# A change to a kernel

A Trainium2 kernel in raw Bass. Each change is traced through the code before it is run; then its result is given, and at the end why.

## The inputs

From the reference program:

~~~python
D_MODEL = 1024
BATCH = 1
SEQ = 1024
DEPTH = 1
DEC_BATCH = 8
DEC_SEQ = 8
PAST_LEN = 1024
PAGE_SIZE = 128
N_HEADS = 16
HEAD_DIM = 64
N_KV_HEADS = 4
GQA_GROUP = N_HEADS // N_KV_HEADS
WINDOW = 128
ATTN_BLOCK = WINDOW
Q_DIM = N_HEADS * HEAD_DIM
KV_DIM = N_KV_HEADS * HEAD_DIM
N_BUCKETS = 32
MAX_EXACT = N_BUCKETS // 2
MAX_DISTANCE = 128
D_CONV = D_MODEL
CONV_WIDTH = 31
N_GROUPS = 4
EXPERTS_PER_GROUP = 8
N_EXPERTS = N_GROUPS * EXPERTS_PER_GROUP
TOP_K = 2
D_EXPERT = 256
MOE_BLOCK = 128
EPS = 1e-6
IN_DIM = 2 * D_CONV + Q_DIM + 2 * KV_DIM + 2 * D_MODEL
SPLITS = [D_CONV, 2 * D_CONV, 2 * D_CONV + Q_DIM, 2 * D_CONV + Q_DIM + KV_DIM,
          2 * D_CONV + Q_DIM + 2 * KV_DIM, 2 * D_CONV + Q_DIM + 2 * KV_DIM + D_MODEL]
kernel_name = "hybrid_conformer_swa_hmoe_step"
_drawn_inputs = setup_inputs
def setup_inputs(seed: int = 0) -> dict:
    key = jax.random.key(seed)
    ks = jax.random.split(key, 28)
    def nrm(k, shape, scale):
        return jax.random.normal(k, shape, jnp.float32) * scale
    return {
        "x_prompt": nrm(ks[0], (BATCH, SEQ, D_MODEL), 1.0),
        "x_sample": nrm(ks[1], (DEC_BATCH, DEC_SEQ, D_MODEL), 1.0),
        "state_conv": nrm(ks[2], (DEC_BATCH, CONV_WIDTH - 1, D_CONV), 0.5),
        "cache_k": nrm(ks[3], (DEC_BATCH, WINDOW, N_KV_HEADS, HEAD_DIM), 1.0),
        "cache_v": nrm(ks[4], (DEC_BATCH, WINDOW, N_KV_HEADS, HEAD_DIM), 1.0),
        "norm_attn_g": 1.0 + nrm(ks[5], (D_MODEL,), 0.05),
        "w_in": nrm(ks[6], (D_MODEL, IN_DIM), D_MODEL ** -0.5),
        "q_norm_g": 1.0 + nrm(ks[7], (HEAD_DIM,), 0.05),
        "k_norm_g": 1.0 + nrm(ks[8], (HEAD_DIM,), 0.05),
        "rel_bias": nrm(ks[9], (N_BUCKETS, N_HEADS), 0.5),
        "attn_sinks": nrm(ks[10], (N_HEADS,), 0.5),
        "w_dw": nrm(ks[11], (CONV_WIDTH, D_CONV), CONV_WIDTH ** -0.5),
        "b_dw": nrm(ks[12], (D_CONV,), 0.02),
        "conv_ln_g": 1.0 + nrm(ks[13], (D_CONV,), 0.05),
        "conv_ln_b": nrm(ks[14], (D_CONV,), 0.02),
        "w_conv_out": nrm(ks[15], (D_CONV, D_MODEL), D_CONV ** -0.5),
        "b_conv_out": nrm(ks[16], (D_MODEL,), 0.02),
        "w_attn_out": nrm(ks[17], (Q_DIM, D_MODEL), Q_DIM ** -0.5),
        "w_out": nrm(ks[18], (D_MODEL, D_MODEL), D_MODEL ** -0.5),
        "norm_ffn_g": 1.0 + nrm(ks[19], (D_MODEL,), 0.05),
        "w_grp": nrm(ks[20], (D_MODEL, N_GROUPS), D_MODEL ** -0.5),
        "b_grp": nrm(ks[21], (N_GROUPS,), 0.01),
        "w_router": nrm(ks[22], (D_MODEL, N_EXPERTS), D_MODEL ** -0.5),
        "b_router": nrm(ks[23], (N_EXPERTS,), 0.01),
        "w_gate": nrm(ks[24], (N_EXPERTS, D_MODEL, D_EXPERT), D_MODEL ** -0.5),
        "w_up": nrm(ks[25], (N_EXPERTS, D_MODEL, D_EXPERT), D_MODEL ** -0.5),
        "w_down": nrm(ks[26], (N_EXPERTS, D_EXPERT, D_MODEL), D_EXPERT ** -0.5),
    }
def setup_inputs(seed=0):
    import zlib
    import numpy as np
    out = dict(_drawn_inputs(seed))
    spreads = {}
    factors = {'q_norm_g': 2.931,
     'attn_sinks': 7.774,
     'conv_ln_b': 3.376,
     'b_grp': 23.667,
     'b_router': 2.704}
    for name, (base, spread) in spreads.items():
        noise = np.random.default_rng([zlib.crc32(name.encode()), seed]).standard_normal(out[name].shape)
        drawn = base * np.exp(spread * noise) if base else spread * noise
        out[name] = jnp.asarray(drawn.astype(out[name].dtype))
    for name, factor in factors.items():
        out[name] = (out[name] * factor).astype(out[name].dtype)
    return out
~~~

## The kernel

This version passes the check below. Parts that the changes do not touch are left out, as marked.

~~~python
from contextlib import ExitStack
import numpy as np
import concourse.bass as bass
from concourse import mybir
F32 = mybir.dt.float32
F16 = mybir.dt.float16
I32 = mybir.dt.int32
U32 = mybir.dt.uint32
ALU = mybir.AluOpType
ACT = mybir.ActivationFunctionType
AX = mybir.AxisListType
ds = bass.ds
P = 128
D = 1024
KC = D // P
SEQ = 1024
NSEQ, DSEQ = 8, 8
T = SEQ + NSEQ * DSEQ
NT = SEQ // P
TT = NT + 1
TP = TT * P
THIRD = 364
TM = 3 * THIRD
TS = NSEQ * DSEQ
HS = TS // 2
SU = 8
HD, NH, NKV = 64, 16, 4
GQ = NH // NKV
# ... lines 29 to 32 left out
NB = 32
RW = 383
# ... lines 35 to 42 left out
NE = NG * EPG
DE = 256
BLK = 128
NOV = 16
NBLK = NE + 2 * NOV
NCOL = (T + BLK - 1) // BLK * NE + 1
RP = 8 + NE
EPS = 1e-6
NEG = -1.0e30
# ... lines 52 to 59 left out
def rows_on_partitions(ap, count, width):
    return bass.AP(tensor=ap.tensor, offset=ap.offset, ap=[[0, count], [1, width]])
def high_weights(g):
    return g.big[:, 0:KC * QKVW // 2].bitcast(F16).rearrange("p (k n) -> p k n", k=KC)
def attention_phase(nc, sem, g, A):
    with ExitStack() as c:
        def sb(name, shape, dt):
            return c.enter_context(nc.sbuf_tensor(name, shape, dt))
# ... lines 68 to 72 left out
        xg = lent_l[:, 0:2 * D].rearrange("p (a n) -> p a n", a=2)
# ... lines 74 to 77 left out
        rel = sb("a_rel", [NB, NH], F32)
        bucket = sb("a_bucket", [NB, RW], F32)
        mask = sb("a_mask", [NH, RW], F32)
        by_dist = sb("a_by_dist", [NH, RW], F32)
        bias = sb("a_bias", [P, NH, 2 * P], F32)
        nsink = sb("a_nsink", [P, NH], F32)
        gq = sb("a_gq", [P, 1], F32)
        gq64 = g.gq64
        gk = sb("a_gk", [P, HD], F32)
# ... lines 87 to 89 left out
        ms = sb("a_ms", [P, NH + NKV], F32)
        rs = sb("a_rs", [P, NH + NKV], F32)
# ... lines 92 to 111 left out
        psS = ps("a_psS", [P, 2, GQ, 2 * P], F32)
        psT = ps("a_psT", [P, KC, P], F32)
        psP = ps("a_psP", [P, 512], F32)
# ... lines 115 to 119 left out
        id_ld, gain_ld, half_done = sem("n_id_ld"), sem("n_gain_ld"), sem("n_half")
        x_ld = [sem("n_x_ld" + n) for n in "abcd"]
        w_ld = [sem("n_w_ld" + n) for n in "abcd"]
        w_high, w_low, sum_done, mean_done, rstd_done, xg_done, xT_done, x_high, xT_free = (
            sem("n_" + n) for n in ("w_high", "w_low", "sum", "mean", "rstd", "xg", "xT", "high", "xT_free"))
        cst_ld, msk_ld, gq_ld, gk_ld, snk_ld = sem("a_cst"), sem("a_msk"), sem("a_gq"), sem("a_gk"), sem("a_snk")
        dist_mm, dist_done, dist_st, bias_ld, sbias_ld, ssnk_ld = (
# ... lines 127 to 132 left out
        sq_done, ss_done, ms_done, rs_done = sem("a_sq"), sem("a_ss"), sem("a_ms"), sem("a_rs")
        qn_done, kn_done, k2_done = sem("a_qn"), sem("a_kn"), sem("a_k2")
# ... lines 135 to 157 left out
        def _(sp):
# ... lines 159 to 162 left out
            def load_w(k):
                if k > 3:
# ... lines 165 to 175 stand in the diff
            load_x(2)
# ... lines 177 to 182 stand in the diff
                load_x(k)
# ... lines 184 to 186 left out
            sp.wait_ge(kn_done, NT)
            sp.dma_start(A["ck_prompt"], kn[:, (NT - 1) % 2, :]).then_inc(out_st, 16)
            sp.dma_start(A["cv_prompt"], qkv[:, (NT - 1) % 2, D + KVW:QKVW]).then_inc(cv_st, 16)
# ... lines 190 to 201 left out
        def _(pool):
            def x_root(t):
# ... lines 204 to 218 stand in the diff
            for i0 in range(0, P, COPIES):
# ... lines 220 to 230 stand in the diff
            for b4 in range(4):
                for r in range(GQ):
                    row = (b4 * GQ + r) * DSEQ
                    for own, first, count in ((0, 0, WIN), (1, WIN + b4 * DSEQ, DSEQ)):
                        pool.dma_start(g.s_bias[row:row + DSEQ, :, first:first + count],
                                       bass.AP(tensor=A["dist_dram"].tensor, offset=r * RW + P - 1 + own * WIN,
                                               ap=[[NH * RW - 1, DSEQ], [GQ * RW, NKV], [1, count]])).then_inc(sbias_ld, 16)
                    pool.dma_start(g.s_nsink[row:row + DSEQ, :],
                                   bass.AP(tensor=A["attn_sinks"].tensor, offset=r,
                                           ap=[[0, DSEQ], [GQ, NKV]]),
# ... lines 241 to 246 left out
        def _(act):
            def x_squares(t):
                act.wait_ge(x_ld[t % 4], 16 * (t // 4 + 1))
                if t:
                    act.wait_ge(sum_done, t)
                act.activation(junk, x_in[:, t % 4], ACT.Square, accum_out=x_ss[:, t:t + 1]).then_inc(sum_done, 1)
            def w_cut(k):
                act.wait_ge(w_ld[k % 4], 16 * (k // 4 + 1))
                act.activation(w_h[:, k], w_in[k % 4], ACT.Copy, scale=S_W).then_inc(w_high, 1)
            def x_turned(t):
                act.wait_ge(xT_done, t + 1)
                act.activation(g.xnT_h[:, :, t * P:(t + 1) * P], psT[:], ACT.Copy, scale=S_X).then_inc(x_high, 1)
            def early_piece(t, nb):
                act.wait_ge(proj_done, 3 * t + nb + 1)
                act.activation(qkv[:, t, nb * 512:(nb + 1) * 512], early_banks[3 * t + nb], ACT.Copy,
                               scale=UNSCALE).then_inc(proj_free, 1)
# ... lines 263 to 274 left out
            def split_qkv(t):
                act.wait_ge(T_done, use_q(t) + 1)
                act.activation(qT_h[:], psT[:], ACT.Copy, scale=gq64[:, 0:1]).then_inc(T_high, 1)
                act.wait_ge(kT_done, t + 1)
                act.wait_ge(o_done, 4 * t)
                for half in range(2):
                    r = slice(half * HD, (half + 1) * HD)
                    dst = kz_h[r, ds(t % 2, 1), half].rearrange("p a k n -> p (a k) n")
                    act.activation(dst, psO[r], ACT.Copy, scale=S_X).then_inc(kv_high, 1)
                act.activation(slot(v_h, t), slot(qkv, t)[:, D + KVW:QKVW], ACT.Copy, scale=S_X).then_inc(kv_high, 1)
            def exps(t, grp, lo):
# ... lines 286 to 290 left out
                act.wait_ge(sk_done, n + 1)
# ... lines 292 to 327 stand in the diff
                    act.wait_ge(o_done, 4 * t + grp - 1)
                n = GQ if first else KC
                act.wait_ge(T_done, use_p(t, grp) + 1)
                act.activation(pT_h[:, grp % 2, 0:n], psT[:, 0:n], ACT.Copy, scale=S_X).then_inc(T_high, 1)
# ... lines 332 to 354 left out
            tile(NT - 1, last=True)
            turned(g.oT_h[:, :, (NT - 1) * P:NT * P], use_q(NT))
        @block.vector
# ... lines 358 to 365 stand in the diff
                dve.wait_ge(rstd_done, t + 1)
                dve.scalar_tensor_tensor(xg[:, t % 2], x_in[:, t % 4], x_rstd[:, t:t + 1], x_gain,
                                         op0=ALU.mult, op1=ALU.mult).then_inc(xg_done, 1)
            def w_rest(k):
                dve.wait_ge(w_high, k + 1)
                dve.scalar_tensor_tensor(w_l[:, k], w_in[k % 4], S_W, w_h[:, k], op0=ALU.mult,
                                         op1=ALU.subtract).then_inc(w_low, 1)
            def x_low(t):
                dve.wait_ge(x_high, t + 1)
                dve.scalar_tensor_tensor(g.xnT_l[:, :, t * P:(t + 1) * P], psT[:], S_X, g.xnT_h[:, :, t * P:(t + 1) * P],
                                         op0=ALU.mult, op1=ALU.subtract).then_inc(xT_free, 1)
# ... lines 377 to 432 left out
            def output(t, grp):
# ... lines 434 to 436 left out
                dve.scalar_tensor_tensor(o_n[:, grp * KVW:(grp + 1) * KVW].rearrange("p (r d) -> p r d", d=HD),
                                         psO[:, :, 0:HD], 1.0 / (S_X * S_X),
                                         rden[:, s].unsqueeze(2).to_broadcast([P, GQ, HD]), op0=ALU.mult,
                                         op1=ALU.mult).then_inc(o_norm, 1)
# ... lines 441 to 473 stand in the diff
            dve.wait_ge(xT_free, TT)
            dve.memset(g.oT_h[:, :, T:TP], 0.0).then_inc(setup_done, 1)
            dve.memset(g.oT_l[:, :, T:TP], 0.0).then_inc(setup_done, 1)
# ... lines 477 to 509 left out
            low_turned(g.oT_l[:, :, (NT - 1) * P:NT * P], g.oT_h[:, :, (NT - 1) * P:NT * P], use_q(NT))
            dve.wait_ge(kn_done, TT)
            dve.tensor_copy(g.v_s[:], qkv[:, NT % 2, D + KVW:QKVW]).then_inc(setup_done, 1)
# ... lines 513 to 522 stand in the diff
                    pe.wait_ge(xT_free, t)
# ... lines 524 to 532 stand in the diff
                                   (w_h[:, k, cols], w_l[:, k, cols]), k == 0, k == KC - 1)
                    if pair == 3:
                        last.then_inc(proj_done, 1)
            def half_piece(t, nb, half):
                if half == 0:
                    pe.wait_ge(proj_free, 3 * t + nb)
# ... lines 539 to 629 left out
                values(t, 3, first)
# ... lines 631 to 653 stand in the diff
            with pe.Fori(1, NT - 1) as t:
                tile(t)
            tile(NT - 1, last=True)
            pe.wait_ge(T_free, use_q(NT))
            pe.wait_ge(o_norm, 4 * NT)
# ... lines 659 to 663 left out
        def sb(name, shape, dt):
            return c.enter_context(nc.sbuf_tensor(name, shape, dt))
# ... lines 666 to 1431 left out
def ffn_phase(nc, sem, g, A):
    with ExitStack() as c:
        def sb(name, shape, dt):
            return c.enter_context(nc.sbuf_tensor(name, shape, dt))
# ... lines 1436 to 1439 left out
        W_GU, W_DN = KC * GU, 2 * D
        wo_h, wo_l = g.wo_h, g.wo_l
        xnT_f = g.xnT[:].rearrange("p a k n -> p (a k n)").bitcast(F32)
# ... lines 1443 to 1451 left out
        rest = W_GU + W_DN
        xg = xnT_f[:, rest:rest + 2 * D].rearrange("p (a n) -> p a n", a=2)
# ... lines 1454 to 1458 left out
        pairs = big_f[:, rest + 2 * D:rest + 2 * D + 2 * NBLK].rearrange("p (b a) -> p b a", a=2)
# ... lines 1460 to 1465 left out
        y_o = hn
# ... lines 1467 to 1476 left out
        oh = small[:, TT * RP:TT * RP + 8 * NE].rearrange("p (k t n) -> p k t n", k=2, n=NE)
# ... lines 1478 to 1480 left out
        r32 = hnT_f[:, 0:KC * RP].rearrange("p (k n) -> p k n", k=KC)
# ... lines 1482 to 1488 stand in the diff
        one = sb("r_one", [1, NE], F32)
        gmx = sb("r_gmx", [P, TT, 8], F32)
        gix = sb("r_gix", [P, TT, 8], U32)
# ... lines 1492 to 1499 left out
        both = sb("r_both", [P, TT, NE], F16)
        prior = sb("r_prior", [P, 2, NE], F16)
        prior_f = sb("r_prior_f", [P, NE], F32)
        rank = sb("r_rank", [P, 2, TT], F32)
        rank_i = sb("r_rank_i", [P, 2, TT], I32)
        level = sb("r_level", [P, 2, TT], I32)
# ... lines 1506 to 1511 stand in the diff
        late = gain[0:1, 7 * NE:7 * NE + 4 * NOV].rearrange("p (a n) -> p a n", a=4)
        cmp = hnT_f[0:1, 0:NOV * NE].rearrange("p (b n) -> p b n", b=NOV)
        psH = ps("o_psH", [P, 2, D], F32)
        psT = ps("o_psT", [P, KC, P], F32)
        psM = ps("o_psM", [P, 512], F32)
# ... lines 1517 to 1522 stand in the diff
        psY = psH[:, 1]
# ... lines 1524 to 1526 left out
        mm, h_done, sum_done, mean_done, rstd_done, hn_done, hn_st, h_st = (
            sem("o_" + n) for n in ("mm", "h", "sum", "mean", "rstd", "hn", "hn_st", "h_st"))
# ... lines 1529 to 1534 stand in the diff
        pairs_ld, late_ld, xg_zero, all_out = sem("e_pairs_ld"), sem("e_late_ld"), sem("e_xg_zero"), sem("e_all_out")
# ... lines 1536 to 1538 left out
        xg_ld = (sem("e_xg_ld0"), sem("e_xg_ld1"))
        y_st = (sem("e_y_st0"), sem("e_y_st1"))
        gu_high, gu_low = (sem("e_gu_high0"), sem("e_gu_high1")), (sem("e_gu_low0"), sem("e_gu_low1"))
        d_high, d_low = sem("e_d_high"), sem("e_d_low")
        xT_done, xT_high, xT_low, gu_mm, th_done, sg_done, hid_done = (
            sem("e_" + n) for n in ("xT", "xT_high", "xT_low", "gu_mm", "th", "sg", "hid"))
        hT_done, hT_high, hT_low, y_mm, y_out = (sem("e_" + n) for n in ("hT", "hT_high", "hT_low", "y_mm", "y_out"))
        idx_done, idx_y_done = sem("e_idx"), sem("e_idx_y")
        block = c.enter_context(nc.Block())
        halves = (slice(0, HK), slice(HK, KC))
        BATCHES = ((0, 4), (4, 7), (7, TT))
# ... lines 1550 to 1560 left out
        def rounds(eng):
            eng.wait_ge(ctl_done, 1)
            return eng.value_load(ctl[0:1, NBLK + NOV:NBLK + NOV + 1], min_val=6, max_val=6 + NOV // 2)
        @block.sync
        def _(sp):
# ... lines 1566 to 1573 left out
            def load_expert(b, f, used):
                for half in range(2):
                    if used:
                        sp.wait_ge(gu_low[half], used)
                    sp.dma_start(gu32[f][:, halves[half]], A[("w_gu0", "w_gu1")[half]][b].rearrange("p (k n) -> p k n", k=HK)
                                 ).then_inc(gu_ld[f][half], 16)
                if used:
                    sp.wait_ge(d_low, used)
                sp.dma_start(d32[f], A["w_dn"][b].rearrange("p (k n) -> p k n", k=2)).then_inc(d_ld[f], 16)
# ... lines 1583 to 1586 left out
            sp.dma_start(rb[:], rows_on_partitions(A["b_rt"], P, RP)).then_inc(rb_ld, 16)
            load_x(2)
            sp.dma_start(iota[:], A["c_iota"]).then_inc(iota_ld, 16)
            sp.dma_start(upper[:], A["c_upper"]).then_inc(upper_ld, 16)
            sp.dma_start(A["pair_dram"].rearrange("(p n) a -> p (n a)", p=P), A["c_unused"]).then_inc(unused_st, 16)
            load_expert(0, 0, 0)
            load_expert(1, 1, 0)
            for t in range(TT):
# ... lines 1595 to 1597 left out
                if t == 4:
                    load_expert(2, 0, 1)
                if t == 6:
# ... lines 1601 to 1619 stand in the diff
                e = sp.value_load(ctl[0:1, ds(b, 1)], min_val=0, max_val=NE - 1)
# ... lines 1621 to 1630 left out
            sp.wait_ge(y_st[0], 32 * few + 64)
            sp.sem_inc(all_out, 1)
            sp.wait_ge(y_st[1], 32 * few + 64)
            sp.sem_inc(all_out, 1)
        @block.gpsimd
        def _(pool):
            def root(t):
                pool.wait_ge(mean_done, t + 1)
                pool.wait_ge(hn_done, t)
                pool.tensor_tensor(rstd[:], ms[:], g.neg_half[:, 0:1], ALU.pow).then_inc(rstd_done, 1)
            def store_hn(t):
                pool.wait_ge(hn_done, t + 1)
                pool.wait_ge(hn_st, 16 * t)
                pool.dma_start(A["hn_dram"][t * P:(t + 1) * P, :], hn[:, t % 2]).then_inc(hn_st, 16)
            def scatter_pairs(n):
                pool.wait_ge(slots_done, n + 1)
                for t in range(*BATCHES[n]):
                    rows = P if t < NT else TS
                    for k in range(2):
# ... lines 1650 to 1671 stand in the diff
                                        out_offset=bass.IndirectOffsetOnAxis(ap=idx_y[:, p:p + 1], axis=0),
                                        in_=y_o[:, p], in_offset=None, compute_op=ALU.add,
                                        bounds_check=T - 1, oob_is_err=False).then_inc(y_st[p], 16)
            pool.iota(pair[:].bitcast(U32)[:, :, :, 0], [[0, 2], [P, TT]], base=0, channel_multiplier=1).then_inc(toks, 1)
            pool.wait_ge(toks, 1)
            pool.wait_ge(unused_st, 16)
            for t in range(TT):
                root(t)
                store_hn(t)
# ... lines 1681 to 1703 stand in the diff
                    gather(4 * v + 8 + q, q % 2, 2 * v + 4 + q // 2)
                    scatter(4 * v + 3 + q, (q + 1) % 2, 2 * v + (q + 3) // 2)
# ... lines 1706 to 1708 left out
        def _(act):
            def turned(t):
                act.wait_ge(T_done, t + 1)
                act.wait_ge(l_mm, t)
                act.activation(hnT_h, psT[:], ACT.Copy, scale=S_X).then_inc(T_high, 1)
            def squares(t):
                act.wait_ge(h_done, t + 1)
                act.wait_ge(mean_done, t)
                if t > 1:
                    act.wait_ge(hn_st, 16 * (t - 1))
# ... lines 1719 to 1734 left out
            def rows(b, p):
                act.wait_ge(xT_done, b + 1)
                act.activation(xT_h[:, p], psT[:], ACT.Copy, scale=S_X).then_inc(xT_high, 1)
# ... lines 1738 to 1745 left out
            def result(b, p, u, first=False):
# ... lines 1747 to 1749 left out
                act.activation(y_o[:, p], psY, ACT.Copy, scale=weight(b)).then_inc(y_out, 1)
            def body(b, i, v, u, first=False):
                p = i % 2
                gate(b, p)
                cut(staged(i + 2, v), p, 0)
                if not first or p:
                    result(b - 1, 1 - p, u if p else u - 1, first)
                rows(b + 2, p)
                hidden(b)
                cut(staged(i + 2, v), p, 1)
                if not first or p:
                    cut_down(staged(i + 1, v), 1 - p)
            act.wait_ge(r_ld, 16)
            act.activation(r_h[:], r32, ACT.Copy, scale=S_W).then_inc(r_cut, 1)
            for t in range(TT):
# ... lines 1765 to 1770 stand in the diff
                if t == 2:
# ... lines 1772 to 1780 left out
            turned(TT - 1)
# ... lines 1782 to 1789 stand in the diff
                    body(4 * v + i, i, v, 2 * v + i // 2)
            b, u = 4 * few + 6, 2 * few + 3
# ... lines 1792 to 1800 left out
        def _(dve):
            steps = []
            def done(ins):
                steps.append(1)
                ins.then_inc(step, 1)
                dve.wait_ge(step, len(steps))
# ... lines 1807 to 1862 left out
            def sum_before(n):
                b = BATCHES[n][0]
# ... lines 1865 to 1870 stand in the diff
                done(dve.tensor_reduce(den[:, 0, a:b], gex[:, a:b], AX.X, ALU.add))
                dve.wait_ge(eexp_out, n + 1)
                done(dve.scalar_tensor_tensor(den[:, 1, a:b], ratio[:, a:b], 1.0, den[:, 0, a:b], op0=ALU.add,
                                              op1=ALU.mult))
                done(dve.reciprocal(den[:, 2, a:b], den[:, 1, a:b]))
                dve.wait_ge(toks, 1)
                dve.tensor_scalar(pair[:, 0, a:b, 1], den[:, 2, a:b], 1.0 / (S_H * S_W), None, ALU.mult)
                done(dve.scalar_tensor_tensor(pair[:, 1, a:b, 1], den[:, 2, a:b], 1.0 / (S_H * S_W), ratio[:, a:b],
                                              op0=ALU.mult, op1=ALU.mult))
            def slots(n):
# ... lines 1881 to 1886 left out
                else:
                    for t in range(a, b):
                        o = t % 4
                        dve.tensor_tensor(picked[:, :, t - a], oh[:, :, o], psR[:, t].unsqueeze(1).to_broadcast([P, 2, NE]),
# ... lines 1891 to 1896 stand in the diff
                                              op0=ALU.mult, op1=ALU.add))
                dve.scalar_tensor_tensor(dest[:, :, a:b], rank[:, :, a:b], float(NCOL), base[:, :, a:b], op0=ALU.mult,
                                         op1=ALU.add).then_inc(slots_done, 1)
            def control():
                dve.wait_ge(rank_mm, len(BATCHES) + 1)
                dve.wait_ge(hn_done, TT)
                dve.wait_ge(l_mm, TT)
# ... lines 1904 to 1909 left out
                which = iota[0:1, 0:NOV]
# ... lines 1911 to 1917 stand in the diff
                done(dve.tensor_tensor(late[:, 1], which, late[:, 1], ALU.subtract))
# ... lines 1919 to 1925 stand in the diff
                done(dve.tensor_scalar(cnt_i[:, NE:NE + 1], cnt[:, 1, NE - 1:NE], 13.0, None, ALU.add))
                dve.tensor_scalar(ctl[:, NBLK + NOV:], cnt_i[:, NE:NE + 1], 1, None, ALU.arith_shift_right).then_inc(ctl_done, 1)
# ... lines 1928 to 1936 left out
            def rows(b, p):
                dve.wait_ge(xT_high, b + 1)
                dve.scalar_tensor_tensor(xT_l[:, p], psT[:], S_X, xT_h[:, p], op0=ALU.mult,
                                         op1=ALU.subtract).then_inc(xT_low, 1)
# ... lines 1941 to 1950 left out
            def body(b, i, first=False):
                p = i % 2
                gate(b, p)
                low(b + 2, staged(i + 2), p, 0)
                rows(b + 2, p)
                hidden(b)
                low(b + 2, staged(i + 2), p, 1)
                if not first:
                    low_down(b + 1, staged(i + 1), 1 - p)
# ... lines 1960 to 1965 left out
# ... lines 1966 to 1971 stand in the diff
# ... lines 1972 to 1987 left out
# ... lines 1988 to 2013 stand in the diff
            few = rounds(dve)
            with dve.Fori(0, few) as v:
# ... lines 2016 to 2024 left out
        def _(pe):
# ... lines 2026 to 2038 left out
            def route(t):
# ... lines 2040 to 2044 left out
                last.then_inc(l_mm, 1)
# ... lines 2046 to 2055 left out
            def totals():
                a, b = BATCHES[-1]
                pe.matmul(psC, ones[:], prior[:, 1], start=True, stop=False)
# ... lines 2059 to 2064 stand in the diff
                for k in range(KC):
                    last = pe.transpose(psT[:, k, :], xg[:, p, k * P:(k + 1) * P], g.ident[:])
                last.then_inc(xT_done, 1)
# ... lines 2068 to 2093 left out
            for t in range(TT):
# ... lines 2095 to 2100 left out
                    route(t - 2)
# ... lines 2102 to 2107 stand in the diff
                    turn_h(t - 1)
                quarter(t, 3)
            ranks(1)
# ... lines 2111 to 2118 stand in the diff
            turn(2, 0, 1)
# ... lines 2120 to 2124 left out
            few = rounds(pe)
# ... lines 2126 to 2140 left out
def program(nc, arrays, debug=None):
    A = dict(arrays)
    A["dist_dram"] = nc.dram_tensor("dist_dram", [COPIES * NH, RW], F32).ap()
    A["gates"] = nc.dram_tensor("gates", [2 * KC, P, TM], F32).ap()
    A["hn_dram"] = nc.dram_tensor("hn_dram", [TP, D], F32).ap()
    A["pair_dram"] = nc.dram_tensor("pair_dram", [P * NCOL, 2], F32).ap()
    g = OnChip()
    with ExitStack() as c:
        def sb(name, shape, dt, ctx=c):
            return ctx.enter_context(nc.sbuf_tensor(name, shape, dt))
        held = []
        def sem(name):
            held.append(nc.alloc_semaphore(name=name))
            return held[-1]
# ... lines 2155 to 2158 left out
        g.ident = sb("ident", [P, P], F32)
        g.neg_half = sb("neg_half", [P, NH + NKV], F32)
        big = g.big = sb("big", [P, KC * TP], F32)
        g.y = big[:, 0:KC * TM].rearrange("p (k n) -> p k n", k=KC)
        pair = big[:].bitcast(F16).rearrange("p (a k n) -> p a k n", a=2, k=KC)
# ... lines 2164 to 2198 left out
def unused_slots():
    pairs = np.zeros((P * NCOL, 2), np.float32)
    pairs[:, 0] = np.full(P * NCOL, T, np.uint32).view(np.float32)
    return pairs.reshape(P, -1)
def layout(x_prompt, x_sample, state_conv, cache_k, cache_v, norm_attn_g, w_in, q_norm_g, k_norm_g, rel_bias,
# ... lines 2204 to 2223 left out
    bucket = np.where(n < NB // 2, n, np.minimum(large, NB - 1))
    inside = (dist >= 0) & (dist < WIN)
    c_bucket = ((bucket[None, :] == np.arange(NB)[:, None]) & inside[None, :]).astype(f)
    c_mask = np.broadcast_to(np.where(inside, f(0), f(NEG)), (NH, RW))
    return {k: np.ascontiguousarray(v) for k, v in {
# ... lines 2229 to 2236 left out
        "w_feat": np.concatenate([bag.reshape(-1, P, KC * P), gated[KC:], chunks(w_conv_out)]),
        "w_out": w_out, "norm_ffn_g": norm_ffn_g,
# ... lines 2239 to 2245 stand in the diff
def kernel(**inputs):
# ... lines 2247 to 2261 left out
~~~

## The check

Each version is built for the chip and then run in the instruction-level simulator with its race detector on. The run must end, and the outputs must be finite and agree with the reference within bounds. A version can fail by a data race, a semaphore race, a deadlock, NaN or inf, wrong values, a read of memory that it has not written, or a refusal by the build. The simulator fills memory that was never written with NaN and refuses most reads of bytes that still belong to an earlier tile. The race detector takes semaphore waits and drains, with what follows from them, as order. Queue order serves between TensorE's matmuls and transposes, except in the row-tile case below; on another engine it does not order a compute instruction's write after an earlier compute instruction's read, whatever the distance. It also counts as data races, when nothing orders them, two engines on one PSUM bank and 32-partition quadrant, reads included; two matmuls from different row tiles of one tiling mode into one bank and quadrant; and two Pool instructions in which different Q7 cores both read or both write the same 16 partitions, the cores being counted from each operand's start partition. A wait on an engine's compute instruction covers its earlier compute instructions. Most reads of SBUF or PSUM bytes last written under another tensor's name are refused, padding included.

## Change 1, to the kernel above

~~~diff
--- before.py
+++ after.py
@@ -165,11 +165,8 @@
                     sp.wait_ge(w_low, k - 3)
                 sp.dma_start(w_in[k % 4], A["w_in"][k * P:(k + 1) * P, COL_Q:COL_Q + QKVW]).then_inc(w_ld[k % 4], 16)
             load_x(0)
-            sp.dma_start(rel[:], A["rel_bias"]).then_inc(cst_ld, 16)
-            sp.dma_start(bucket[:], A["c_bucket"]).then_inc(msk_ld, 16)
-            sp.dma_start(mask[:], A["c_mask"]).then_inc(gq_ld, 16)
+            sp.dma_start(g.ident[:], A["c_ident"]).then_inc(id_ld, 16)
             sp.dma_start(x_gain, rows_on_partitions(A["norm_attn_g"], P, D)).then_inc(gain_ld, 16)
-            sp.dma_start(g.ident[:], A["c_ident"]).then_inc(id_ld, 16)
             load_x(1)
             load_w(0)
             load_w(1)
@@ -177,6 +174,9 @@
             load_x(3)
             load_w(2)
             load_w(3)
+            sp.dma_start(rel[:], A["rel_bias"]).then_inc(cst_ld, 16)
+            sp.dma_start(bucket[:], A["c_bucket"]).then_inc(msk_ld, 16)
+            sp.dma_start(mask[:], A["c_mask"]).then_inc(gq_ld, 16)
             sp.dma_start(gq[:], A["gq2"]).then_inc(gk_ld, 16)
             for k in range(4, KC):
                 load_w(k)
@@ -204,15 +204,20 @@
                 pool.wait_ge(mean_done, t + 1)
                 pool.tensor_tensor(x_rstd[:, t:t + 1], x_ms[:, t:t + 1], g.neg_half[:, 0:1], ALU.pow).then_inc(rstd_done, 1)
             pool.memset(g.neg_half[:], -0.5).then_inc(half_done, 1)
-            pool.dma_start(gk[:], rows_on_partitions(A["k_norm_g"], P, HD)).then_inc(snk_ld, 16)
-            pool.dma_start(nsink[:], rows_on_partitions(A["attn_sinks"], P, NH)).then_inc(snk_ld, 16)
             pool.wait_ge(half_done, 1)
-            x_root(0)
-            x_root(1)
+            for t in range(4):
+                x_root(t)
+                if t == 1:
+                    pool.dma_start(gk[:], rows_on_partitions(A["k_norm_g"], P, HD)).then_inc(snk_ld, 16)
+                    pool.dma_start(nsink[:], rows_on_partitions(A["attn_sinks"], P, NH)).then_inc(snk_ld, 16)
             pool.wait_ge(dist_done, 1)
             pool.dma_start(A["dist_dram"].rearrange("(c h) r -> h c r", h=NH),
                            by_dist[:].unsqueeze(1).to_broadcast([NH, COPIES, RW])).then_inc(dist_st, 16)
-            for t in range(2, TT):
+            def root(t):
+                pool.wait_ge(ms_done, t + 1)
+                pool.wait_ge(k2_done, t)
+                pool.tensor_tensor(rs[:], ms[:], g.neg_half[:, 0:NH + NKV], ALU.pow).then_inc(rs_done, 1)
+            for t in range(4, 7):
                 x_root(t)
             pool.wait_ge(dist_st, 16)
             pool.wait_ge(w_low, KC)
@@ -220,11 +225,9 @@
                 pool.dma_start(bias[i0:i0 + COPIES],
                                bass.AP(tensor=A["dist_dram"].tensor, offset=P - 1 - i0,
                                        ap=[[NH * RW - 1, COPIES], [RW, NH], [1, 2 * P]])).then_inc(bias_ld, 16)
-            def root(t):
-                pool.wait_ge(ms_done, t + 1)
-                pool.wait_ge(k2_done, t)
-                pool.tensor_tensor(rs[:], ms[:], g.neg_half[:, 0:NH + NKV], ALU.pow).then_inc(rs_done, 1)
+            x_root(7)
             root(0)
+            x_root(8)
             root(1)
             pool.memset(g.s_bias, NEG).then_inc(blocked, 1)
             pool.wait_ge(blocked, 1)
@@ -292,36 +295,37 @@
                 act.activation(esk[:, s], sk[:, s], ACT.Exp).then_inc(esk_done, 1)
             x_squares(0)
             x_squares(1)
+            x_turned(0)
             w_cut(0)
-            x_turned(0)
+            x_turned(1)
             w_cut(1)
-            x_turned(1)
             x_squares(2)
+            w_cut(2)
+            w_cut(3)
+            x_turned(2)
             x_squares(3)
-            w_cut(2)
-            x_turned(2)
-            w_cut(3)
+            w_cut(4)
             x_turned(3)
-            w_cut(4)
+            w_cut(5)
             x_squares(4)
-            w_cut(5)
+            w_cut(6)
+            w_cut(7)
             x_turned(4)
             x_squares(5)
-            w_cut(6)
             x_squares(6)
             x_turned(5)
-            w_cut(7)
             x_squares(7)
-            x_turned(6)
-            x_squares(8)
             for nb in range(3):
                 early_piece(0, nb)
             squares(0)
+            x_turned(6)
+            x_squares(8)
             x_turned(7)
-            for nb in range(3):
-                early_piece(1, nb)
+            early_piece(1, 0)
+            early_piece(1, 1)
+            x_turned(8)
+            early_piece(1, 2)
             squares(1)
-            x_turned(8)
             act.wait_ge(setup_done, 2)
             def turned_p(t, grp, first):
                 if not first or grp > 1:
@@ -358,8 +362,6 @@
         def _(dve):
             dve.memset(kz_h[:], 0.0).then_inc(setup_done, 1)
             dve.memset(kz_l[:], 0.0).then_inc(setup_done, 1)
-            dve.wait_ge(dist_mm, 1)
-            dve.tensor_tensor(by_dist[:], psP[0:NH, 0:RW], mask[:], ALU.add).then_inc(dist_done, 1)
             def x_scale(t):
                 dve.wait_ge(sum_done, t + 1)
                 dve.tensor_scalar(x_ms[:, t:t + 1], x_ss[:, t:t + 1], 1.0 / D, EPS, ALU.mult, ALU.add).then_inc(mean_done, 1)
@@ -441,33 +443,35 @@
             dve.wait_ge(gain_ld, 16)
             x_scale(0)
             x_scale(1)
+            x_low(0)
             w_rest(0)
-            x_low(0)
+            x_low(1)
             w_rest(1)
-            x_low(1)
             x_scale(2)
+            w_rest(2)
+            w_rest(3)
+            x_low(2)
             x_scale(3)
-            w_rest(2)
-            x_low(2)
-            w_rest(3)
+            w_rest(4)
             x_low(3)
-            w_rest(4)
+            dve.wait_ge(dist_mm, 1)
+            dve.tensor_tensor(by_dist[:], psP[0:NH, 0:RW], mask[:], ALU.add).then_inc(dist_done, 1)
+            w_rest(5)
             x_scale(4)
-            w_rest(5)
+            w_rest(6)
+            w_rest(7)
             x_low(4)
             x_scale(5)
-            w_rest(6)
             x_scale(6)
             x_low(5)
-            w_rest(7)
-            x_scale(7)
-            x_low(6)
-            x_scale(8)
             dve.wait_ge(gk_ld, 16)
             dve.tensor_scalar(gq64[:], gq[:], S_X, None, ALU.mult).then_inc(setup_done, 1)
             dve.wait_ge(snk_ld, 32)
             dve.tensor_scalar(nsink[:], nsink[:], -1.0, None, ALU.mult).then_inc(setup_done, 1)
+            x_scale(7)
             mean_squares(0)
+            x_low(6)
+            x_scale(8)
             x_low(7)
             norms(0)
             x_low(8)
@@ -513,10 +517,11 @@
             dve.tensor_copy(g.k_s[:], kn[:, NT % 2, :]).then_inc(setup_done, 1)
         @block.tensor
         def _(pe):
-            pe.wait_ge(cst_ld, 16)
-            pe.wait_ge(msk_ld, 16)
-            pe.wait_ge(gq_ld, 16)
-            pe.matmul(psP[0:NH, 0:RW], rel[:], bucket[:], start=True, stop=True).then_inc(dist_mm, 1)
+            def distances():
+                pe.wait_ge(cst_ld, 16)
+                pe.wait_ge(msk_ld, 16)
+                pe.wait_ge(gq_ld, 16)
+                pe.matmul(psP[0:NH, 0:RW], rel[:], bucket[:], start=True, stop=True).then_inc(dist_mm, 1)
             def x_turn(t):
                 pe.wait_ge(xg_done, t + 1)
                 if t:
@@ -524,9 +529,11 @@
                 for k in range(KC):
                     last = pe.transpose(psT[:, k, :], xg[:, t % 2, k * P:(k + 1) * P], g.ident[:])
                 last.then_inc(xT_done, 1)
-            def early_pieces(t, pair):
+            def early_pieces(t, pair, some=(0, 1, 2)):
                 pe.wait_ge(w_low, 2 * pair + 2)
-                for nb in range(3):
+                for nb in some:
+                    if t == 1 and pair == 0 and nb == 2:
+                        pe.wait_ge(dist_done, 1)
                     cols = slice(nb * 512, (nb + 1) * 512)
                     for k in (2 * pair, 2 * pair + 1):
                         last = mm3(pe, early_banks[3 * t + nb], (g.xnT_h[:, k, t * P:(t + 1) * P], g.xnT_l[:, k, t * P:(t + 1) * P]),
@@ -631,23 +638,24 @@
             pe.wait_ge(id_ld, 16)
             x_turn(0)
             x_turn(1)
-            pe.wait_ge(dist_done, 1)
             pe.wait_ge(xT_free, 2)
             early_pieces(0, 0)
             x_turn(2)
+            early_pieces(0, 1)
+            x_turn(3)
+            distances()
             early_pieces(1, 0)
-            x_turn(3)
-            early_pieces(0, 1)
             early_pieces(1, 1)
             x_turn(4)
             early_pieces(0, 2)
             x_turn(5)
+            early_pieces(0, 3)
+            x_turn(6)
             early_pieces(1, 2)
-            x_turn(6)
-            early_pieces(0, 3)
             x_turn(7)
-            early_pieces(1, 3)
+            early_pieces(1, 3, (0, 1))
             x_turn(8)
+            early_pieces(1, 3, (2,))
             pe.wait_ge(proj_free, 6)
             pe.wait_ge(xT_free, TT)
             tile(0, first=True)
@@ -1482,7 +1490,7 @@
         ss = sb("o_ss", [P, 1], F32)
         ms = sb("o_ms", [P, 1], F32)
         rstd = sb("o_rstd", [P, 1], F32)
-        iota = sb("r_iota", [P, NE], F32)
+        iota = sb("r_iota", [P, P], F32)
         upper = sb("r_upper", [P, P], F32)
         upper_h = sb("r_upper_h", [P, P], F16)
         ones = sb("r_ones", [P, P], F16)
@@ -1506,6 +1514,11 @@
         base = sb("r_base", [P, 2, TT], F32)
         dest = sb("r_dest", [P, 2, TT], U32)
         pair = sb("r_pair", [P, 2, TT, 2], F32)
+        below_T = sb("r_below_T", [P, TT], F32)
+        table = sb("r_table", [P, NE], U32)
+        part = sb("r_part", [P, NE], F32)
+        in_slot = xnT_f[:, rest + 2 * D + 2 * DE:rest + 2 * D + 4 * DE].bitcast(F16).rearrange("p (k t n) -> p k t n", k=2, t=4)
+        at_expert = upper[:].bitcast(F16).rearrange("p (k t n) -> p k t n", k=2, t=4)
         ctl = sb("r_ctl", [1, NBLK + NOV + 1], I32)
         cnt = gain[0:1, 0:5 * NE].rearrange("p (a n) -> p a n", a=5)
         cnt_i = gain[0:1, 5 * NE:6 * NE + 2].bitcast(I32)
@@ -1517,6 +1530,7 @@
         psN = ps("o_psN", [P, 512], F32)
         psR = psM[:, 0:TT * NE].rearrange("p (t n) -> p t n", n=NE)
         psC = psH[:, 1, 0:NE]
+        psS = psM[:, TT * NE:(TT + 1) * NE]
         psX = psN[:, 0:2 * P].rearrange("p (k n) -> p k n", k=2)
         psL = psN[:, 2 * P:2 * P + RP]
         psG = psH[:, 0].rearrange("p (a n) -> p a n", a=2)
@@ -1529,6 +1543,7 @@
         T_done, T_high, T_low, l_mm, l_done, r_cut = (
             sem("o_" + n) for n in ("T", "T_high", "T_low", "l_mm", "l", "r_cut"))
         picked_done = sem("r_picked")
+        in_slot_done, table_mm, table_done = sem("r_in_slot"), sem("r_table_mm"), sem("r_table_done")
         step, gexp, gexp_out, eexp, eexp_out, both_done, rank_mm, slots_done, toks, scat, ctl_done = (
             sem("r_" + n) for n in ("step", "gexp", "gexp_out", "eexp", "eexp_out", "both", "rank_mm", "slots", "toks",
                                     "scat", "ctl"))
@@ -1601,19 +1616,19 @@
                     load_expert(3, 1, 2)
             sp.wait_ge(mm, TT)
             load_expert(4, 2, 0)
-            load_expert(5, 3, 0)
             by_column = A["pair_dram"].rearrange("(p n) a -> n p a", p=P)
             sp.dma_start(pairs[:, NE:].rearrange("p b a -> p (b a)"), A["c_unused"][:, 0:4 * NOV]).then_inc(late_ld, 16)
+            sp.wait_ge(xg_ld[0], 16)
+            load_expert(5, 3, 0)
+            few = rounds(sp)
+            sp.wait_ge(h_st, 16 * TT)
+            sp.wait_ge(l_mm, TT)
+            load_expert(6, 4, 0)
             sp.wait_ge(scat, 16 * 2 * TT)
-            sp.dma_start(pairs[:, 0:NE], A["pair_dram"].rearrange("(p n) a -> p n a", p=P)[:, 0:NE]).then_inc(pairs_ld, 16)
-            few = rounds(sp)
             sp.wait_ge(late_ld, 16)
             for i in range(NOV):
                 col = sp.value_load(ctl[0:1, NBLK + i:NBLK + i + 1], min_val=0, max_val=NCOL - 1)
                 sp.dma_start(pairs[:, NE + 2 * i + 1], by_column[ds(col, 1)].rearrange("n p a -> (n p) a")).then_inc(late_ld, 16)
-            sp.wait_ge(h_st, 16 * TT)
-            sp.wait_ge(l_mm, TT)
-            load_expert(6, 4, 0)
             for b in range(7, 12):
                 load_expert(b, (b - 7) % 4, b - 3 if b > 10 else b - 4)
             def load_any(b, f):
@@ -1650,22 +1665,31 @@
                         pool.indirect_dma_start(out=A["pair_dram"],
                                                 out_offset=bass.IndirectOffsetOnAxis(ap=dest[0:rows, k, t:t + 1], axis=0),
                                                 in_=pair[0:rows, k, t, :], in_offset=None).then_inc(scat, 16)
-            def gather(b, p, u, first=False):
-                if not first:
-                    pool.wait_ge(xg_ld[p], 16 * u)
+            def gather_static(b):
+                if b > 1:
+                    pool.wait_ge(xT_done, b - 1)
+                pool.indirect_dma_start(out=xg[:, b % 2], out_offset=None, in_=A["hn_dram"],
+                                        in_offset=bass.IndirectOffsetOnAxis(ap=table[:, b:b + 1], axis=0),
+                                        bounds_check=T - 1, oob_is_err=False).then_inc(xg_ld[b % 2], 16)
+            def scatter_static(b):
+                pool.wait_ge(y_out, b + 1)
+                pool.indirect_dma_start(out=A["y_all"],
+                                        out_offset=bass.IndirectOffsetOnAxis(ap=table[:, b:b + 1], axis=0),
+                                        in_=y_o[:, b % 2], in_offset=None, compute_op=ALU.add,
+                                        bounds_check=T - 1, oob_is_err=False).then_inc(y_st[b % 2], 16)
+            def gather(b, p, u):
+                pool.wait_ge(xg_ld[p], 16 * u)
                 pool.tensor_copy(idx[:, p:p + 1], token(b)).then_inc(idx_done, 1)
-                pool.wait_ge(idx_done, b + 1)
-                if not first:
-                    pool.wait_ge(xT_done, b - 1)
+                pool.wait_ge(idx_done, b - 7)
+                pool.wait_ge(xT_done, b - 1)
                 pool.sem_inc(gather_go, 1)
                 pool.indirect_dma_start(out=xg[:, p], out_offset=None, in_=A["hn_dram"],
                                         in_offset=bass.IndirectOffsetOnAxis(ap=idx[:, p:p + 1], axis=0),
                                         bounds_check=T - 1, oob_is_err=False).then_inc(xg_ld[p], 16)
-            def scatter(b, p, u, first=False):
-                if not first:
-                    pool.wait_ge(y_st[p], 16 * u)
+            def scatter(b, p, u):
+                pool.wait_ge(y_st[p], 16 * u)
                 pool.tensor_copy(idx_y[:, p:p + 1], token(b)).then_inc(idx_y_done, 1)
-                pool.wait_ge(idx_y_done, b + 1)
+                pool.wait_ge(idx_y_done, b - 2)
                 pool.wait_ge(y_out, b + 1)
                 pool.sem_inc(scatter_go, 1)
                 pool.indirect_dma_start(out=A["y_all"],
@@ -1681,23 +1705,22 @@
                 if t == 6:
                     scatter_pairs(0)
             scatter_pairs(1)
+            pool.wait_ge(hn_st, 16 * TT)
+            pool.wait_ge(xg_zero, 1)
+            pool.wait_ge(table_done, 3)
+            gather_static(0)
+            gather_static(1)
             scatter_pairs(2)
-            pool.wait_ge(hn_st, 16 * TT)
             pool.wait_ge(h_st, 16 * TT)
-            pool.wait_ge(xg_zero, 1)
+            for b in range(2, 6):
+                gather_static(b)
+            scatter_static(0)
+            gather_static(6)
+            scatter_static(1)
+            gather_static(7)
+            scatter_static(2)
+            few = rounds(pool)
             pool.wait_ge(pairs_ld, 16)
-            gather(0, 0, 0, True)
-            gather(1, 1, 0, True)
-            gather(2, 0, 1)
-            gather(3, 1, 1)
-            gather(4, 0, 2)
-            gather(5, 1, 2)
-            scatter(0, 0, 0, True)
-            gather(6, 0, 3)
-            scatter(1, 1, 0, True)
-            gather(7, 1, 3)
-            scatter(2, 0, 1)
-            few = rounds(pool)
             pool.wait_ge(late_ld, 16 * NOV + 16)
             with pool.Fori(0, few) as v:
                 for q in range(4):
@@ -1765,6 +1788,9 @@
                 if t:
                     turned(t - 1)
                 squares(t)
+                if t == TT - 1:
+                    act.activation(xg.rearrange("p a (m n) -> p (a m) n", n=P), g.ident[:].unsqueeze(1).to_broadcast([P, 2 * KC, P]),
+                                   ACT.Copy, scale=0.0).then_inc(xg_zero, 1)
                 if t == 1:
                     cut(staged(0), 0, 0)
                     cut(staged(0), 0, 1)
@@ -1782,8 +1808,13 @@
             exps(2)
             rows(0, 0)
             rows(1, 1)
-            for i in range(6):
-                body(i, i, 0, i // 2, i < 2)
+            act.wait_ge(scat, 16 * 2 * TT)
+            act.dma_start(pairs[:, 0:NE], A["pair_dram"].rearrange("(p n) a -> p n a", p=P)[:, 0:NE]).then_inc(pairs_ld, 16)
+            body(0, 0, 0, 0, True)
+            act.wait_ge(pairs_ld, 16)
+            body(1, 1, 0, 0, True)
+            for i in range(2, 6):
+                body(i, i, 0, i // 2, False)
             few = rounds(act)
             with act.Fori(0, few) as v:
                 for i in range(6, 10):
@@ -1865,6 +1896,28 @@
                 dve.wait_ge(both_done, MARKS[n - 1])
                 done(dve.tensor_reduce(prior_f[:], both[:, 0:b].rearrange("p t e -> p e t"), AX.X, ALU.add))
                 dve.tensor_copy(prior[:, n - 1], prior_f[:]).then_inc(both_done, 1)
+            def experts_of(n):
+                a, b = BATCHES[n]
+                if n:
+                    tokens(n - 1)
+                for t, w in ((a, b - a),) if n < 2 else ((a, 1), (a + 1, 1)):
+                    o = t % 4
+                    last = dve.tensor_tensor(at_expert[:, :, o:o + w], oh[:, :, o:o + w],
+                                             below_T[:, t:t + w].unsqueeze(1).unsqueeze(3).to_broadcast([P, 2, w, NE]), ALU.mult)
+                done(last)
+            def slots_of(n):
+                a, b = BATCHES[n]
+                w = b - a
+                dve.tensor_tensor(in_slot[:, :, 0:w], iota[:].unsqueeze(1).unsqueeze(1).to_broadcast([P, 2, w, P]),
+                                  rank[:, :, a:b].unsqueeze(3).to_broadcast([P, 2, w, P]),
+                                  ALU.is_equal).then_inc(in_slot_done, 1)
+            def tokens(n):
+                dve.wait_ge(table_mm, n + 1)
+                if n == 0:
+                    dve.tensor_scalar(part[:], psS, float(T), None, ALU.add).then_inc(table_done, 1)
+                else:
+                    dve.wait_ge(table_done, n)
+                    dve.tensor_tensor(part[:] if n == 1 else table[:], psS, part[:], ALU.add).then_inc(table_done, 1)
             def shares(n):
                 a, b = BATCHES[n]
                 dve.wait_ge(gexp_out, n + 1)
@@ -1891,6 +1944,10 @@
                                           ALU.mult).then_inc(picked_done, 1)
                 dve.wait_ge(picked_done, (1, 2, 4)[n])
                 done(dve.tensor_reduce(rank[:, :, a:b], picked[:, :, 0:w], AX.X, ALU.add))
+                if b == TT:
+                    slots_of(n)
+                    shares(n)
+                    tokens(n)
                 done(dve.tensor_copy(rank_i[:, :, a:b], rank[:, :, a:b]))
                 done(dve.tensor_scalar(level[:, :, a:b], rank_i[:, :, a:b], 7, None, ALU.arith_shift_right))
                 done(dve.scalar_tensor_tensor(base[:, :, a:b], level[:, :, a:b], float(NE - P * NCOL), eid[:, :, a:b],
@@ -1911,7 +1968,7 @@
                 done(dve.tensor_tensor(cmp, cnt[:, 1].unsqueeze(1).to_broadcast([1, NOV, NE]),
                                        which.unsqueeze(2).to_broadcast([1, NOV, NE]), ALU.is_le))
                 done(dve.tensor_reduce(late[:, 0], cmp, AX.X, ALU.add))
-                done(dve.tensor_tensor(cmp, iota[0:1].unsqueeze(1).to_broadcast([1, NOV, NE]),
+                done(dve.tensor_tensor(cmp, iota[0:1, 0:NE].unsqueeze(1).to_broadcast([1, NOV, NE]),
                                        late[:, 0].unsqueeze(2).to_broadcast([1, NOV, NE]), ALU.is_equal))
                 done(dve.tensor_tensor(cmp, cmp, cnt[:, 2].unsqueeze(1).to_broadcast([1, NOV, NE]), ALU.mult))
                 done(dve.tensor_reduce(late[:, 1], cmp, AX.X, ALU.add))
@@ -1919,7 +1976,7 @@
                 done(dve.scalar_tensor_tensor(late[:, 1], late[:, 1], float(NE), late[:, 0], op0=ALU.mult, op1=ALU.add))
                 done(dve.tensor_scalar(late[:, 1], late[:, 1], float(NE), float(NCOL - 1), ALU.add, ALU.min))
                 done(dve.tensor_scalar(late[:, 0], late[:, 0], float(NE - 1), None, ALU.min))
-                dve.tensor_copy(ctl[:, 0:NE], iota[0:1])
+                dve.tensor_copy(ctl[:, 0:NE], iota[0:1, 0:NE])
                 for spare in range(2):
                     dve.tensor_copy(ctl[:, NE:NBLK].rearrange("p (b a) -> p b a", a=2)[:, :, spare], late[:, 0])
                 dve.tensor_copy(ctl[:, NBLK:NBLK + NOV], late[:, 1])
@@ -1966,6 +2023,9 @@
             dve.wait_ge(iota_ld, 16)
             dve.wait_ge(upper_ld, 16)
             done(dve.tensor_copy(upper_h[:], upper[:]))
+            dve.wait_ge(toks, 1)
+            done(dve.tensor_copy(below_T[:], pair[:].bitcast(U32)[:, 0, :, 0]))
+            done(dve.tensor_scalar(below_T[:], below_T[:], -float(T), None, ALU.add))
             for t in range(TT):
                 residual(t)
                 if t:
@@ -1988,26 +2048,29 @@
                 if t == 4:
                     pick(0, 4)
                     mark(0, 4)
+                    experts_of(0)
                 if t == 5:
                     shares(0)
                     sum_before(1)
                     slots(0)
+                    slots_of(0)
                 if t == 7:
                     pick(4, 7)
                     mark(4, 7)
                     shares(1)
                     sum_before(2)
+                    experts_of(1)
             pick(7, 8)
+            slots_of(1)
             turned(TT - 1)
             mark(7, 8)
             logits(TT - 1)
             pick(8, TT)
             mark(8, TT)
-            shares(2)
+            experts_of(2)
             slots(2)
-            dve.memset(xg, 0.0).then_inc(xg_zero, 1)
+            rows(0, 0)
             control()
-            rows(0, 0)
             rows(1, 1)
             for i in range(6):
                 body(i, i, i == 0)
@@ -2059,6 +2122,17 @@
                 for s in range(a, b):
                     last = pe.matmul(psC, ones[:], both[:, s], start=False, stop=s == b - 1)
                 last.then_inc(rank_mm, 1)
+            def place(n):
+                a, b = BATCHES[n]
+                pe.wait_ge(in_slot_done, n + 1)
+                if n:
+                    pe.wait_ge(table_done, n)
+                for t in range(a, b):
+                    rows = P if t < NT else TS
+                    for k in range(2):
+                        last = pe.matmul(psS, in_slot[0:rows, k, t - a], at_expert[0:rows, k, t % 4],
+                                         start=t == a and k == 0, stop=t == b - 1 and k == 1)
+                last.then_inc(table_mm, 1)
             def turn(b, p, u):
                 pe.wait_ge(xg_ld[p], 16 * u + 16)
                 pe.wait_ge(xT_low, b)
@@ -2102,6 +2176,8 @@
                 if t == 6:
                     pe.wait_ge(step, 2)
                     ranks(0)
+                if t == 7:
+                    place(0)
                 quarter(t, 1)
                 quarter(t, 2)
                 if t:
@@ -2111,8 +2187,10 @@
             route(TT - 2)
             turn_h(TT - 1)
             route(TT - 1)
+            place(1)
             ranks(2)
             totals()
+            place(2)
             turn(0, 0, 0)
             turn(1, 1, 0)
             gate_up(0, 0, True)
@@ -2239,7 +2317,7 @@
         "w_rt": np.concatenate([w_grp, np.zeros((D, 8 - NG), f), w_router], 1).reshape(KC, P, RP).transpose(1, 0, 2),
         "b_rt": np.concatenate([b_grp, np.full(8 - NG, NEG, f), b_router]), "w_gu0": gu[:, :, 0:gu.shape[2] // 2], "w_gu1": gu[:, :, gu.shape[2] // 2:], "w_dn": dn,
         "c_ident": np.eye(P, dtype=f), "c_bucket": c_bucket, "c_mask": c_mask,
-        "c_iota": np.broadcast_to(np.arange(NE, dtype=f), (P, NE)),
+        "c_iota": np.broadcast_to(np.arange(P, dtype=f), (P, P)),
         "c_upper": np.triu(np.ones((P, P), f), 1), "c_unused": unused_slots()}.items()}
 OUTPUTS = {"y_all": (TP, D), "sc_prompt": (D, HIST), "ck_prompt": (WIN, KVW), "cv_prompt": (WIN, KVW),
            "sc_sample": (D, NSEQ, HIST), "ck_sample": (NSEQ, WIN, KVW), "cv_sample": (NSEQ, WIN, KVW)}
~~~

### Trace

1. Hunks in order.
- SP: `rel`, `bucket`, `mask` load after `load_w(3)`; `g.ident` loads earlier.
- Pool: `x_root` calls, the `gk` and `nsink` loads and `root` move.
- ACT and DVE: the startup order of cuts, turns and scales changes; the `by_dist` add moves after `x_low(3)`.
- PE: `distances()` moves after `x_turn(3)`; `early_pieces` gains `some` and a `dist_done` wait.
- FFN SBUF: `iota` becomes [P, P]; `below_T`, `table`, `part` are new; `in_slot` is a view of `xnT_f`, `at_expert` a view of `upper`.
- FFN PSUM: `psS` is columns 288 to 319 of `psM`, beside `psR` at 0 to 287. Semaphores `in_slot_done`, `table_mm`, `table_done` are new.
- SP, Pool, ACT: gathers 0 to 7 and scatters 0 to 2 take indices from `table`; the `pairs` load moves to ACT, as does the zeroing of `xg`.
- DVE: `experts_of`, `slots_of`, `tokens`; `shares(2)` moves into `slots(2)`; `rows(0, 0)` precedes `control()`.
- PE: `place(n)`. Host: `c_iota` widens.

2. Does the new startup order deadlock? `x_turn(2)` follows `early_pieces(0, 0)`, which needs `w_low` 2; DVE gives that at `w_rest(1)`, before `x_low(2)`. `early_pieces(0, 1)` needs `w_low` 4, and `w_rest(3)` also precedes `x_low(2)`. `x_turn(3)` needs `x_low(2)` and `x_scale(3)`; neither needs `dist_mm`. PE then issues `distances()`, and DVE waits for it after `x_low(3)`. Middle: `early_pieces(0, 3)` needs `w_low` 8, and `w_rest(7)` precedes `x_low(4)`. Last: `x_turn(8)` needs `x_scale(8)`. Pool's `x_root(8)` sits behind `root(0)`, which needs `ms_done` 1 from `mean_squares(0)`, two lines before `x_scale(8)`. No cycle appears.

3. `psP` gets the distances at [0:16, 0:383]. The guard `if t == 1 and pair == 0 and nb == 2` suggests that it is `early_banks[5]`; that list is left out. `pe.wait_ge(dist_done, 1)` then precedes the first write of that bank, so the DVE read is finished. `proj_done` still rises in the order 0 to 5: t=0 at `early_pieces(0, 3)`, then (1, 0), (1, 1), then (1, 2) after `x_turn(8)`. ACT reads in that order, with `x_turned(8)` between. This closes.

4. New views. `in_slot` has 512 fp32 words, which is 1024 fp16 = 2·4·128. With rest = 4096 + 2048 = 6144 it spans 8704 to 9216, and `xnT` holds 2·8·1152 fp16 = 9216 words: an exact fit. `at_expert` has 2·4·32 = 256 fp16 = 128 fp32, all of `upper`; `done(dve.tensor_copy(upper_h[:], upper[:]))` has read it earlier. Other users of the `xnT_f` tail are left out. New SBUF is 384 + 36 + 128 + 128 bytes per partition, and the total cannot be formed.

5. Are the numbers exact? `below_T` is token − 1088, from −1088 to −1, exact in fp16. A used slot sums to token − T and an empty one to 0; `tokens(0)` adds T, giving T for empty, which `bounds_check=T - 1` drops. For t=8 only rows 0:64 enter. The three batches sum through `part` into `table`. Correct.

6. Reuse of `at_expert`. Batch 0 fills slots 0–3, batch 1 slots 0–2, batch 2 slots 3 and 0. `experts_of(1)` begins with `tokens(0)`, which waits `table_mm` 1, so place(0) has read slots 0–2. `experts_of(2)` waits `table_mm` 2 likewise. `in_slot` is rewritten by `slots_of(1)` after `experts_of(1)`, and by `slots_of(2)` after `experts_of(2)`. Safe.

7. Does the start flag of `psS` harm `psR`? It clears the bits of the whole `psM` bank, but the `psR` groups end inside their own `ranks` call and PE issues calls in order. No group is open across `place`.

8. Who touches the `psM` bank at the same time? `psS` and `psR` share one 2 KiB bank on all four quadrants. For PE `place(n)` against DVE reads of `psR`: `pe.wait_ge(in_slot_done, n + 1)` is signalled after the `psR` reads of `slots(n)`, so that direction is ordered. The other direction is `tokens(n)` reading `psS` against the next `ranks`.

9. Batch 2 by hand. PE order: `place(1)`, `ranks(2)`, `totals()`, `place(2)`. DVE order: `pick(8, TT)`, `mark(8, TT)`, `experts_of(2)`, `slots(2)`. `experts_of(2)` begins with `tokens(1)`: `dve.wait_ge(table_mm, 2)`, `dve.wait_ge(table_done, 1)`, then `dve.tensor_tensor(part[:] ..., psS, part[:], ALU.add)`. So that read starts once place(1) ends, just when PE moves on to `ranks(2)`, which fills the `psR` columns of tiles 7 and 8.

10. Could `ranks(2)` be held until `tokens(1)` is done? Its body is left out and unchanged. It needs the marks, which `mark(8, TT)` supplies before `tokens(1)`; a wait on those covers only earlier DVE work. The signal that follows the read is `table_done` 2, and among the printed PE lines only `place(2)` waits for it, after `ranks(2)`. `table_done` is new, so the unchanged `ranks` body cannot wait for it. A wait on something after `slots(2)` would deadlock, since that needs the ranks. Both engines are thus free together on one bank, at different columns. The Trainium skill's page PSUM — Partial Sum Buffer says that TensorE writing and VectorE reading the same bank and quadrant collide even on disjoint columns, and that the hardware does not stall.

11. `tokens(0)` against `ranks(1)` has the same shape: `mark(4, 7)` and `sum_before(2)` precede `experts_of(1)`. There PE still has the t=8 work first, whose waits are partly left out, so it stays only possible. `tokens(2)` has no such follower: the next printed PE calls are turns and gates outside `psM`.

12. Remaining places. `gather_static(2)` waits `xT_done` 1, and `turn(0, 0, 0)` has by then waited `xg_ld[0]` 16, so SP's wait at 16 has one source. Dynamic counts: gather(8) takes `idx_done` 1 and scatter(3) takes `idx_y_done` 1, as `b - 7` and `b - 2` give. ACT's zeroing of `xg` reads `g.ident`, finite, with scale 0.0, and Pool waits `xg_zero`. The first two `step` counts precede `below_T` if `upper_h` is among them; those lines are left out.

13. Weighing: startup order, arithmetic and buffer reuse hold. The fault is the unordered pair of `tokens(1)` reading `psS` and `ranks(2)` writing `psR` in the same bank. The forecast is a data race reported as a PSUM bank conflict, with the `tokens(0)` and `ranks(1)` pair as a possible earlier one.

Verdict before the run: it fails with a data race (chance of passing: 14 in 100).

### Result

The version failed with a data race.

~~~text
PsumBankConflict: PSUM bank conflict (core 0): DVE READ(o_psM) and the earlier PE WRITE(o_psM) both use PSUM bank 6, partitions 0-31, and nothing orders them: the earlier instruction is PE instruction #7166 and engine DVE is only synchronized with PE instructions through #7113.
Prior Instruction I-10860 :  PE Matmult out=[dt.float32@o_psM_set+192:[[512, 128], [1, 32]]] in=[dt.float16@r_both_set+192:[[288, 128], [1, 32]], dt.float16@r_upper_h_set:[[128, 128], [1, 128]]] start_tensor_calc=False stop_tensor_calc=True tile_size=(128, 128) tile_position=(0, 0)  update:S[r_rank_mm]++1
Current Instruction I-9755 : DVE TensorScalarPtr wait:S[r_table_mm]>=1 out=[dt.float32@r_part_set:[[32, 128], [1, 32]]] in=[dt.float32@o_psM_set+288:[[512, 128], [1, 32]], 1088] op0=AluOpType.add reverse0=False op1=AluOpType.bypass reverse1=False apply_transpose=False is_tensor_scalar_addr=False is_scalar_tensor_tensor=False is_tensor_tensor_scan=False negate_second_output=False  update:S[r_table_done]++1
~~~

## Trying a fix

Step 11 names this pair: I-10860, at `o_psM_set+192`, is the tile 6 write of `ranks(1)`; I-9755 is `tokens(0)` reading +288. Synchronization through #7113 misses #7166. Step 10 covers the twin. Each `ranks` must wait for the preceding `table_done`; `place` waits too late.

~~~diff
--- before.py
+++ after.py
@@ -2184,4 +2184,5 @@
                     turn_h(t - 1)
                 quarter(t, 3)
+            pe.wait_ge(table_done, 1)
             ranks(1)
             route(TT - 2)
@@ -2189,4 +2190,5 @@
             route(TT - 1)
             place(1)
+            pe.wait_ge(table_done, 2)
             ranks(2)
             totals()
~~~

Each new wait puts the `psS` read before the next `psR` write. `tokens(0)` needs `place(0)` and `tokens(1)` needs `place(1)`, both issued before the respective wait, so no cycle appears, provided `slots(1)`, which is not printed, follows `experts_of(1)`. No count or space changes. A hidden fault may remain: `rows(0, 0)` now precedes `control()`, and the placement of `xT_h` and `xT_l` against `cmp` is left out. A pass is more likely than not. Chance of passing: 77 in 100.

The patched version passed the check.

The run confirms that the build, the order and the values pass the check with both waits; it was not run on a chip. The patch is a cure: each `psS` read now precedes the next `psR` write. It gives up the overlap of `tokens` with `ranks` and the PE work queued behind. Neither hunk was tested alone, and no message named the `ranks(2)` pair. The forecast made the absence of a cycle depend on where the unprinted `slots(1)` stands; the run ended, so no deadlock arose.

## Why change 1 failed

The deciding rule stands in the check and in the Trainium skill's page on PSUM: two engines that access one bank and quadrant with nothing to order them can collide, even at disjoint columns. Before the change the printed lines had no `psS` in `psM`, so `tokens` and its read beside the next `ranks` did not exist. By that page a chip is harmed when the two accesses collide in time: the run ends with an error status, and the colliding read can return wrong data (not run).

The trace in hindsight. Steps 8 to 11 decided it. The mechanism is right, but the reported pair is the one that step 11 ranked second.

Step 11, "it stays only possible": the message names this very pair, `tokens(0)` against `ranks(1)`, as unordered. The t=8 work that PE issues first does not order it.

Step 5, "from −1088 to −1": `below_T` reaches 1151 − 1088 = 63 in the padded rows of tile 8; `0:TS` keeps those out.

Step 4's rest = 6144 assumes GU = 512, which is left out. Step 8 relies on a `slots(1)` call that is not printed. Step 10 reasons about an unprinted `ranks` body.

The `tokens(1)` pair is not named by any run; the patched version orders it with the wait for `table_done` 2 before `ranks(2)`.

To carry over. When a new PSUM region shares a bank with an existing one, check each new access, read or write, against every access by another engine to the same bank and 32-partition quadrant, earlier and later, and see that a wait, or what follows from one, orders the two.
